# A change to a kernel

A Trainium2 kernel in raw Bass. Each change is traced through the code before it is run; then its result is given, and at the end why.

## The inputs

From the reference program:

~~~python
D_MODEL = 1024
BATCH = 1
SEQ = 512
DEPTH = 1
GRID_W = 64
CTX_LEN = 256
CHUNK = 128
RET_HEADS = 4
RET_DK = 128
RET_DV = 128
ML_HEADS = 4
ML_DH = 128
RET_W = RET_HEADS * RET_DK
RET_VW = RET_HEADS * RET_DV
ML_W = ML_HEADS * ML_DH
N_ML_GATES = 4 * ML_HEADS
FFN_HIDDEN = -((-8 * D_MODEL) // (3 * 256)) * 256
ROPE_BASE = 10000.0
EPS = 1e-6
IN_WIDTHS = (RET_W, RET_W, RET_VW, RET_VW, ML_W, ML_W, ML_W, ML_W, N_ML_GATES, D_MODEL, D_MODEL)
IN_COLS = sum(IN_WIDTHS)
DEPTH_2 = 4
N_MIXERS = 3
N_A = (DEPTH_2 + 2) // 3
N_B = (DEPTH_2 + 1) // 3
N_C = DEPTH_2 // 3
NORM_EPS = 1e-6
Q_BLOCK = 128
NEG_INF = -1e30
MOD_GAIN = 0.5
A_HEADS = 8
A_Q_RANK = 512
A_KV_RANK = 256
A_NOPE = 128
A_ROPE = 64
A_VDIM = 128
A_WIDTH = A_HEADS * A_VDIM
A_IN = A_Q_RANK + A_KV_RANK + A_ROPE + A_WIDTH
B_HEADS = 16
B_KV_HEADS = 4
B_GROUP = B_HEADS // B_KV_HEADS
B_HDIM = 64
B_WINDOW = 128
B_BLOCK = 128
B_WIDTH = B_HEADS * B_HDIM
B_KVW = B_KV_HEADS * B_HDIM
C_WIDTH = D_MODEL
def setup_inputs(seed=0):
    out = dict(first_inputs(seed))
    for name, value in second_inputs(seed + 1).items():
        if name != "x":
            out[name + "_2"] = value
    return out
def setup_inputs(seed=0):
    import zlib
    import numpy as np
    out = dict(_drawn_inputs(seed))
    spreads = {}
    factors = {'norm1_gain': 5.105,
     'norm2_gain': 8.0,
     'g_pre_2': 7.23,
     'g_post_2': 8.0,
     'a_g_q_2': 8.0,
     'a_g_kv_2': 8.0,
     'b_sink_2': 8.0,
     'c_conv_b_2': 5.258,
     'c_f_freq_2': 8.0}
    for name, (base, spread) in spreads.items():
        noise = np.random.default_rng([zlib.crc32(name.encode()), seed]).standard_normal(out[name].shape)
        drawn = base * np.exp(spread * noise) if base else spread * noise
        out[name] = __import__('jax').numpy.asarray(drawn.astype(out[name].dtype))
    for name, factor in factors.items():
        out[name] = (out[name] * factor).astype(out[name].dtype)
    return out
~~~

## The kernel

This version passes the check below. Parts that the changes do not touch are left out, as marked.

~~~python
import math
from collections import deque
from contextlib import ExitStack
import numpy as np
import concourse.bass as bass
from concourse import mybir
F32 = mybir.dt.float32
F32R = mybir.dt.float32r
ALU = mybir.AluOpType
ACT = mybir.ActivationFunctionType
AX = mybir.AxisListType
P = 128
# ... lines 13 to 17 left out
CSEG, XSEG = SEGS[:1], SEGS[1:]
# ... lines 19 to 41 left out
    def of(self, name):
        return self.sem, self.at[name] if self.counted else self.at.get(name, 0)
# ... lines 44 to 61 left out
    def wait_ge(self, sem, n):
        if n > self.top.get(sem.name, 0):
            self.top[sem.name] = n
            if self.engine is not None:
                self.engine.wait_ge(sem, n)
# ... lines 67 to 76 left out
def build_program(nc, I, O):
# ... lines 78 to 85 left out
    act = Signal(sem("act_stage_done"))
    dve = Signal(sem("dve_stage_done"))
    pool = Signal(sem("pool_stage_done"))
# ... lines 89 to 119 left out
    epsc = sb([P, 4], name="eps")
# ... lines 121 to 133 left out
    HH = sb([P, KD, T], F32R, "hh", sH)
    HL = sb([P, KD, T], F32R, "hl", sH)
    H = (HH, HL)
# ... lines 137 to 225 left out
    def stage(kind, *args):
        order.append((kind, args))
# ... lines 228 to 263 left out
    def prepare(lows=True):
# ... lines 265 to 269 left out
        stage("weights", m)
# ... lines 271 to 298 left out
    def condition_two():
        stage("cond2", mods["last"])
        for n in range(4):
            t = tmps.take()
            stage("cond2s", n, t)
# ... lines 304 to 344 left out
                for c, g in enumerate(gs):
                    evac(c)(g)
        return [lambda k=k: step(k) for k in range(nk)]
    class Two:
        def __init__(self, n, wide, nk, rhs, sx, sc, stay=True, early=XSEG, late=CSEG):
            self.n, self.stay = n, stay
            self.main_tiles = [Tile(nk, rhs, sx, early, 0) for _ in range(n)]
            self.ctx_tiles = [Tile(nk, rhs, sc, late, 0) for _ in range(n)]
            self.steps = [(i, k) for k in range(nk) for i in range(wide)] + [(i, k) for i in range(wide, n) for k in range(nk)]
        def main(self, i, k):
            g = self.main_tiles[i]
            if self.stay and (i, k) == self.steps[0]:
                let_go(wt["at"] // 8)
                m = wt["at"] // 8
                held.update(range(m, m + self.n))
                wt["cap"] = min(m + self.n - 1, wt["limit"])
            if k == 0:
                g.banks = [banks.take()]
            block(g, k)
            stage("product", g, k)
        def context(self, i, k):
            g = self.ctx_tiles[i]
            if k == 0:
                g.banks = [banks.take()]
            m, c = g.blocks[k] = self.main_tiles[i].blocks[k]
            wt["cap"] = wt["limit"]
            wt["end"][m] = (g, k)
            stage("product", g, k)
            if c == SLOT - P:
                give(m)
    def play(stages):
        for f in stages:
            f()
    def chunks_of(a, b):
        return [(c0, min(b, c0 + 512)) for c0 in range(a, b, 512)]
    def rms_stages(rid, X, src, a, b, width, nk):
        cs = chunks_of(a, b)
        bk = [banks.take() for _ in cs]
        for k in range(nk):
            t = tmps.take()
            stage("square", rid, X, src[k], k, a, b, t)
            stage("sum_squares", rid, k, nk, cs, bk, t)
            tmps.drop(t)
        R = tmps.take()
        stage("rstd", [(rid, a, b, width, cs, bk, R, (pe, ("sq", rid, nk - 1)))])
        banks.drop(*bk)
        return R
    def norm_stages(gen, src, segs, A_, B_, coef, off, R, rname, hfree):
        prev = None
        for k in range(KD):
            t = tmps.take()
            stage("norm_a", gen, k, src[k], segs, A_, B_, coef, off, R, rname, hfree, t)
            if prev:
                stage("norm_b", gen, prev[0], segs, B_, off, prev[1])
                tmps.drop(prev[1])
            prev = (k, t)
        stage("norm_b", gen, prev[0], segs, B_, off, prev[1], R)
        tmps.drop(prev[1], R)
        return [(dve, ("H", gen, k)) for k in range(KD)]
    b_shift = banks.take()
    cs0, bk0 = chunks_of(0, T), [banks.take() for _ in range(2)]
    banks.drop(b_shift)
    t_cb = [tmps.take() for _ in range(2)]
    R0 = tmps.take()
    tmps.drop(*t_cb)
    stage("begin")
    for k in range(KD):
        t = tmps.take()
        stage("shift", k)
        stage("square", 0, F, [(s_x[k], "x")], k, 0, T, t)
        stage("sum_squares", 0, k, KD, cs0, bk0, t)
        tmps.drop(t)
# ... lines 417 to 422 stand in the diff
    tH = norm_stages(0, [[(s_x[k], "x")] for k in range(KD)], SEGS, (COEF[:, 8:16], COEF[:, 0:8]),
                     (MODC[:, 0:8], MODX[:, 0:8]), (dve, "coef1"), 0, R0, (act, ("rstd", 0)), None)
    h0 = tH
    qr, kr, pp, vbuf = Ring(2), Ring(2), Ring(5), Ring(2)
    SW64 = ((0, 64, 64), (64, 0, 64))
    SW32 = ((0, 32, 32), (32, 0, 32), (64, 96, 32), (96, 64, 32))
    SC = float(P) ** -0.5
    got = {}
    def v_stages(ph, pair):
        def evac(g):
            v = vbuf.take()
            got["v", ph, pair] = v
            for i in range(3):
# ... lines 436 to 443 stand in the diff
        a_, c_ = g.groups[i]
        j, m = tmps.take(), tmps.take()
        stage("rope", g, b, ps[:, b.i, 0:c_ - a_], cs, cs_mark, scale, swap, j, m, name)
        banks.drop(b)
        def turn():
            stage("rope_add", c_ - a_, cs, j, m, name)
            tmps.drop(j)
        def high():
            stage("rope_split", m, c_ - a_, hi, lo, name, free)
        def low():
            stage("rope_split_lo", m, c_ - a_, hi, lo, name)
            tmps.drop(m)
        for n, f in enumerate((turn, high, low)):
            later(f, n)
    def rope_plain(g, i, scale, dst, name, place):
        b = g.banks[i]
        j, m = tmps.take(), tmps.take()
        stage("rope_plain", g, b, ps[:, b.i, :], scale, j, m, dst, name, place)
        banks.drop(b)
        tmps.drop(j, m)
    def kq_stages(ph, h, rot):
        def evac_k(g):
            k = kr.take()
            got["k", ph, h] = k
            stage("evict", g, g.banks[0], ps[:, g.banks[0].i, 0:NC_], K1[:, k.i, 0:NC_], SC, ("kc", ph, h), k)
            banks.drop(g.banks[0])
            if rot:
                rope_plain(g, 1, SC, K1[:, k.i, NC_:T], ("kx", ph, h), k)
            else:
                stage("evict", g, g.banks[1], ps[:, g.banks[1].i, :], K1[:, k.i, NC_:T], SC, ("kx", ph, h), k)
                banks.drop(g.banks[1])
        def evac_q(g):
            q = qr.take()
            got["q", ph, h] = q
            if rot:
                rope_plain(g, 0, 1.0, Q1[:, q.i, :], ("q", ph, h), q)
            else:
                stage("evict", g, g.banks[0], ps[:, g.banks[0].i, :], Q1[:, q.i, :], 1.0, ("q", ph, h), q)
                banks.drop(g.banks[0])
        return tile_stages(KD, H, tH, SEGS, evac_k) + tile_stages(KD, H, tH, XSEG, evac_q)
    def ret_stages(h):
        box = {}
        def step(t):
            if t == 0:
                box["o"] = banks.take()
            if t < 6:
                b, m = banks.take(), tmps.take() if t < 2 else None
                box[t] = (b, m)
                stage("r_score", h, t, got["k", 0, h], got["q", 0, h], b, m)
            if 0 <= t - 1 < 6:
                b, m = box[t - 1]
                p = pp.take()
                box["p", t - 1] = p
                stage("r_weigh", h, t - 1, b, m, p)
                banks.drop(b)
                if m:
                    tmps.drop(m)
            if t == 3 and h < 3:
                stage("decay", h + 1)
            if t >= 2:
                p = box["p", t - 2]
                stage("r_value", h, t - 2, p, box["o"], got["v", 0, h // 2])
                pp.drop(p)
            if t == 7:
                kr.drop(got["k", 0, h])
                qr.drop(got["q", 0, h])
                stage("r_out", h, box["o"])
                banks.drop(box["o"])
                if h % 2:
                    vbuf.drop(got["v", 0, h // 2])
        return [lambda t=t: step(t) for t in range(8)]
# ... lines 515 to 535 left out
    def rg_stages(c):
# ... lines 537 to 541 left out
        return tile_stages(KD, H, tH, XSEG, evac)
    raw_gate = {}
    def mg_stages():
# ... lines 545 to 548 left out
        return tile_stages(KD, H, tH, SEGS, evac)
# ... lines 550 to 664 left out
    def mo_stages(c):
# ... lines 666 to 670 left out
        return tile_stages(KD, H, tH, XSEG, evac)
# ... lines 672 to 697 left out
    play(tile_stages(KD, H, tH, XSEG, first_gates.append))
# ... lines 699 to 703 left out
    play(tile_stages(KD, H, tH, XSEG, first_gates.append))
# ... lines 705 to 710 left out
    for c in range(8):
# ... lines 712 to 716 left out
        if c:
            for _ in range(2):
                play(tile_stages(KD, H, tH, XSEG, u.append))
# ... lines 720 to 741 left out
    for c in range(8):
        play(tile_stages(KD, H, mH, XSEG, ev_out(c), off=NC_, warm=() if c else [(None, 9)]))
# ... lines 744 to 747 left out
    R = rms_stages(1, F, x1, NC_, T, D, KD)
    tH = norm_stages(1, x1, XSEG, (COEF[:, 0:8],), (MODX[:, 24:32],), (dve, "coef2"), NC_, R, (act, ("rstd", 1)), (pe, last_tile["x1"]))
    align()
    entry = {}
    def context_norm(c):
        if c < 4:
# ... lines 754 to 760 left out
            for i in range(2):
                stage("square", (10, 0), F, [(s_ctx, "ctx")], 2 * c + i, 0, NC_, t[i])
            def after():
# ... lines 764 to 766 left out
                if c == 3:
                    entry["R"] = tmps.take()
                    stage("rstd", [((10, 0), 0, NC_, D, CSEG, entry["b"], entry["R"], (pe, ("sq", (10, 0), KD - 1)))])
                    banks.drop(*entry["b"])
            return after
        for k in (2 * c - 8, 2 * c - 7):
            t = tmps.take()
            stage("norm_a", (10, 0), k, [(s_ctx, "ctx")], CSEG, (COEF[:, 40:48],), (MODC[:, 48:56],), (dve, ("coef_in", 0)), 0, entry["R"],
                  (act, ("rstd", (10, 0))), (pe, last_tile["gates"]), t)
# ... lines 776 to 780 left out
    def square_sums(c):
# ... lines 782 to 784 left out
        stage("square", 2, F, [(dve, ("ffn", 1, c))], c, NC_, T, t)
# ... lines 786 to 790 left out
    for half in range(2):
        for jj in range(11):
            u = []
            for _ in range(2):
                play(tile_stages(KD, H, tH, XSEG, u.append, off=NC_, warm=() if half or jj or u else [(None, 18)]))
# ... lines 796 to 819 left out
    def first_in(evac):
# ... lines 821 to 823 left out
        R = tmps.take()
        stage("rstd", [((10, NC_), NC_, T, D, XSEG, bk[0], R, (pe, "gain_sum"))])
# ... lines 826 to 829 left out
        first = Two(3, 3, KD, H, sc, sx, True, CSEG, XSEG)
        for n, (i, k) in enumerate(first.steps):
            first.main(i, k)
# ... lines 833 to 836 left out
        for k in range(KD):
            t = tmps.take()
            stage("norm_a", (10, NC_), k, [(dve, ("ffn", 1, k))], XSEG, (COEF[:, 32:40],), (MODX[:, 48:56],), (dve, "coef_gain"), 0, R,
                  (act, ("rstd", (10, NC_))), (pe, last_tile["gates"]), t)
# ... lines 841 to 844 left out
            if k == 4:
                for i in range(3):
                    evac(i)(first.main_tiles[i])
        stage("norm_b", (10, NC_), prev[0], XSEG, (MODX[:, 48:56],), 0, prev[1], R)
        tmps.drop(prev[1], R)
        first.ctx_tiles[0].warm = [(None, 8)]
        for n, (i, k) in enumerate(first.steps):
            first.context(i, k)
            if n % KD == KD - 1:
                ahead(min(wt["at"] // 8 + AHEAD, wt["limit"]))
        h_done[0] = {a: (dve, ("H", (10, a), KD - 1)) for a in (0, NC_)}
        for i in range(3):
            evac(i)(first.ctx_tiles[i])
        stage("rope2_in")
        def final():
            yield
            R = tmps.take()
            stage("rstd", [(2, NC_, T, D, XSEG, bk[1], R, (pe, "plain_sum"))])
# ... lines 863 to 892 left out
    def layer_out(l, tO, att_end):
        src = out_begin(l, tO, att_end, XSEG)
        ja, sums = tmps.take(), {}
        for k in range(KD):
            stage("fetch_x", l, k, NC_, T, att_end)
            play(tile_stages(KD, H, src, XSEG, lambda g, k=k: out_evac(l, k, g, att_end, ja, sums), warm=() if k else [(None, 9)]))
        bk, R = [banks.take()], tmps.take()
        stage("out_sum", l, XSEG, bk, ja, sums[NC_])
        stage("rstd", [(("out", l, NC_), NC_, T, D, XSEG, bk, R, (pe, ("osum", l, NC_)))])
# ... lines 902 to 908 left out
    def cross(before, l, first, leave, n):
# ... lines 910 to 923 left out
        for k in range(2):
            stage("fetch_x", q, k, 0, T, att_end)
            play(tile_stages(KD, H, src, SEGS, lambda g, k=k: out_evac(q, k, g, att_end, ja, sums), warm=() if k else [(None, 9)]))
        last = Two(6, 0, KD, H, src, src)
# ... lines 928 to 933 left out
        R = tmps.take()
# ... lines 935 to 948 left out
        stage("rstd", [root_of(NC_, T, bx)])
        banks.drop(*bx)
        idle = banks.take()
        def new(k, a, b):
            stage("out_add", q, k, a, b, R, k == KD - 1 and a == 0)
            t = tmps.take()
            stage("square", (10 + l, a), F, [(dve, ("xn", q, k, a))], k, a, b, t)
# ... lines 956 to 978 left out
        stage("rstd", [((10 + l, NC_), NC_, T, D, XSEG, bx, Rn, (pe, ("sq", (10 + l, NC_), KD - 1))), root_of(0, NC_, bc)])
# ... lines 980 to 984 left out
        def norm(a, b, k, t):
            A_, B_, hfree = at[a]
            stage("norm_a", (10 + l, a), k, [(dve, ("xn", q, k, a))], ((a, b),), (A_,), (B_,), (dve, ("coef_in", l)), 0, Rn,
                  (act, ("rstd", (10 + l, a))), hfree, t)
# ... lines 989 to 992 left out
        for k in range(KD):
            t = tmps.take()
            norm(NC_, T, k, t)
            square = new(k, 0, NC_)
# ... lines 997 to 1003 left out
            for i in range(3):
                first.main(i, k)
            sum_new(k, 0, NC_, bc, square)
# ... lines 1007 to 1009 left out
        h_done[l] = {a: (dve, ("H", (10 + l, a), KD - 1)) for a in (0, NC_)}
        for k in range(KD):
            stage("park", l, k, 0, NC_, [(dve, ("xn", q, k, 0))])
        stage("rstd", [((10 + l, 0), 0, NC_, D, CSEG, bc, Rn, (pe, ("sq", (10 + l, 0), KD - 1)))])
        banks.drop(*bc)
        pump(3)
        for i in range(3):
            leave(i)(first.main_tiles[i])
# ... lines 1018 to 1026 left out
    def normed(l):
        sx, sc = ([(dve, ("H", (10 + l, a), k)) for k in range(KD)] for a in (NC_, 0))
# ... lines 1029 to 1036 left out
    class Attend:
        def __init__(self, ptr):
            self.ptr, self.before, self.chunk, self.nt, self.n = ptr, None, None, 0, 0
            self.rests, self.first, self.side = deque(), [], [0, 0]
# ... lines 1041 to 1044 left out
        def later(self, f, n=0):
            if self.before is None:
                self.first.append(f)
# ... lines 1048 to 1051 left out
        def begin(self):
            for f in self.first:
                f()
            self.first = []
# ... lines 1056 to 1157 left out
    def mla(l, j, enter, with_ctx, att_free):
# ... lines 1159 to 1166 left out
        def latent_squares(base, nk, segs):
            a, b = segs[0][0], segs[-1][1]
            t = [tmps.take() for _ in range(nk)]
            for k in range(nk):
                stage("square", ("lat", l, base), CQ[:, base:base + nk], [(act, ("cq", l, base + k, x)) for x, _ in segs], k, a, b, t[k])
            return t
        def latent_norm(base, nk, segs, width, gain, squares):
# ... lines 1174 to 1179 left out
            R = tmps.take()
            stage("rstd", [(rid, a, b, width, cs, bk, R, (pe, ("sq", rid, nk - 1)))])
# ... lines 1182 to 1194 left out
        play(tile_stages(KD, H, tH, gr, cq(3)))
        squares = latent_squares(0, 4, gr)
        play(tile_stages(KD, H, tH, SEGS, cq(4)))
# ... lines 1198 to 1201 left out
        play(tile_stages(KD, H, tH, SEGS, cq(5)))
# ... lines 1203 to 1205 left out
        play(tile_stages(KD, H, tH, SEGS, ev_kr))
# ... lines 1207 to 1213 left out
        for c in range(8):
            play(tile_stages(KD, H, tH, gr, gate(c)))
# ... lines 1216 to 1228 left out
        def make_v(pair):
            def evac(g):
                v = vb.take()
                b2["v", pair] = v
                for i in range(3):
                    stage("evict", g, g.banks[i], ps[:, g.banks[i].i, :], V2[:, v.i, 2 * i:2 * i + 2, :].rearrange("p a b -> p (a b)"),
                          1.0, ("v2", l, pair, i), (v, free))
                    banks.drop(g.banks[i])
            play(tile_stages(2, CKP, tk, None, evac, tok=6, at=att.spare(), pumps=0))
        def make_qr(pair):
            def evac(g):
                q = qrb.take()
                b2["qr", pair] = q
                for i, (a, b) in enumerate(g.groups):
                    stacked(g, i, QR[:, q.i, :, :], ("qr" if a == NC_ else "qrc", l, pair), (q, free), att.later)
            play(tile_stages(4, CQP, tq, gr, evac, warm=() if pair else [(None, 9)], at=att.spare()[2 - len(gr):2], pumps=0))
# ... lines 1245 to 1264 left out
        def attend_head(h):
            between = beside_head(h)
            for q0, n, k1 in ((2, 2, T), (0, 1, NC_)):
# ... lines 1268 to 1270 left out
                for i in range(n):
                    end = i == n - 1 and (q0 == 0 or not with_ctx)
                    v, q = b2["v", h // 2], b2["qr", h // 2]
                    att.push({"l": l, "kind": "mla", "h": h, "qt": q0 + 2 * i, "qts": (q0 + 2 * i, q0 + 2 * i + 1), "k1": k1, "i": i,
                              "keys": list(range(k1 // P)), "box": bx, "done": i == n - 1, "q0": q0, "n": n, "pair": h // 2,
# ... lines 1276 to 1286 left out
        att.begin()
# ... lines 1288 to 1294 left out
    def two_in(before, l, evac):
        sx, sc, tH = normed(l)
        first = Two(6, 3, KD, H, sx, sc)
        cross(before, l, first, evac, 6)
        for i, k in first.steps[3 * KD:]:
            first.main(i, k)
            if k == KD - 1:
                pump()
                evac(i)(first.main_tiles[i])
        for n, (i, k) in enumerate(first.steps):
            first.context(i, k)
            if n % KD == KD - 1:
                ahead(min(wt["at"] // 8 + AHEAD, wt["limit"]))
            if k == KD - 1:
                evac(i)(first.ctx_tiles[i])
# ... lines 1310 to 1312 left out
    def swa(l, before, att_free):
# ... lines 1314 to 1316 left out
        play(tile_stages(KD, H, tH, SEGS, silu_evac(l, 6)))
        stage("setup2", t)
        tmps.drop(t)
        play(tile_stages(KD, H, tH, SEGS, silu_evac(l, 7)))
# ... lines 1321 to 1325 left out
        def make_v():
# ... lines 1327 to 1330 left out
            play(tile_stages(KD, H, tH, None, evac, tok=6, at=(5, 6, 7)))
        def make_k(n):
# ... lines 1333 to 1342 left out
            play(tile_stages(KD, H, tH, SEGS, evac, at=att.spare()[1:][::-1], pumps=0))
        def make_q(n):
# ... lines 1345 to 1350 left out
            play(tile_stages(KD, H, tH, SEGS, evac, at=att.spare()[0:2], pumps=0))
        def attend_tile(tile):
            q, k = b2["q2", tile], b2["kg", tile // 2]
            for q0 in (2, 4, 0):
                bx = {}
                for i in range(2):
# ... lines 1357 to 1361 left out
                    att.push({"l": l, "kind": "swa", "h": tile, "qt": qt, "i": i, "keys": keys, "box": bx, "done": i == 1, "q0": q0, "n": 2,
                              "pair": 0, "v": V4[:, :, tile // 2 * P:tile // 2 * P + P], "q": Q2[:, q.i, :, :], "k": [KG[x][:, k.i, :] for x in range(2)],
# ... lines 1364 to 1376 left out
        att.begin()
# ... lines 1378 to 1390 left out
    SPECTRA = (4, 1, 5, 2, 6, 3, 7)
# ... lines 1392 to 1399 left out
    def hyena(l, before, att_free):
        plain.update(i for i, x in enumerate(tiles) if isinstance(x, tuple) and x[0] in ("long", "short"))
# ... lines 1402 to 1438 left out
        for base in range(6, 24, 6):
            for c in range(6):
                if base in nets and c in (0, 3):
                    next(nets[base])
                play(tile_stages(KD, H, tH, SEGS, conv(base + c)))
# ... lines 1444 to 1548 left out
        first = spectra(0, SPECTRA[0])
        for c in range(8):
            play(tile_stages(KD, H, tH, SEGS, gate(c)))
            if c < 6:
                for _ in range(2):
                    next(first)
        assert next(first, 1) == 1
# ... lines 1556 to 1605 left out
    before = mla(0, 0, enter_0, True, start_free)
    before = swa(1, before, tail(0))
    before = hyena(2, before, tail(1))
    def enter_3(gr, cq):
        first = Two(3, 3, KD, H, *normed(3)[:2], False)
        cross(before, 3, first, cq, 6)
        return normed(3)[2], None
    before = mla(3, 1, enter_3, False, tail(2))
# ... lines 1614 to 1632 left out
    def tensor_program(e, w):
# ... lines 1634 to 1689 left out
        def product(g, k):
# ... lines 1691 to 1694 left out
            for (a, b), p in zip(g.groups, g.banks):
                if k == 0:
                    w.wait_ge(*emptied(p))
                R = (g.rhs[0][:, k, a - g.off:b - g.off], g.rhs[1][:, k, a - g.off:b - g.off])
                x = mm3(ps[:, p.i, 0:b - a], L, R, k == 0, k == g.nk - 1)
            done(x, g, k, k == g.nk - 1)
        def tokens(g, k):
# ... lines 1702 to 1704 left out
            R = weights_at(g, k, 2)
# ... lines 1706 to 1843 left out
        def value(u, c, n, p):
# ... lines 1845 to 1849 left out
            for q in range(n):
                kt = u["keys"][2 * c + q]
                w.wait_ge(*act.of(("v2", l, u["pair"], kt // 2)))
# ... lines 1853 to 1908 left out
            for g in range(2):
                for k in range(nk):
                    z = 512 * k + 256 * g
                    x = e.matmul(ps[:, bk.i, 256 * g:256 * g + 256], table("fwd", seg, g, k, f * P, f * P + P), ZT[seg][:, z:z + 256],
                                 start=k == 0, stop=k == nk - 1)
            x.then_inc(*pe.up(("fwd", m, o, f)))
        def inverse(m, o, f, seg, ib):
            n = SEG[seg][1]
            h, nt = n // 2, n // P
            w.wait_ge(*dve.of(("y", m, o, f)))
            w.wait_ge(*s_tab[2 * seg + 1].of(("inv", seg)))
            y = YR[seg][f % 2]
            for c in range(2):
                if f == 0:
                    wait_all(w, ib)
                for g in range(2):
                    first = g == 0 and (seg == 1 or c == 0)
                    last = g == 1 and (seg == 1 or c == 1)
                    x = e.matmul(inv_at(n, ib, c)[:, h * g:h * g + h], y[:, 256 * g + P * c:256 * g + P * c + P], table("inv", seg, g, f, 0, h),
                                 start=f == 0 and first, stop=f == nt - 1 and last)
            x.then_inc(*pe.up(("inv", m, o, f)))
        do = {"shift": shift, "zeros": zeros, "sum_squares": sum_squares, "gain_sum": gain_sum, "plain_sum": plain_sum, "product": product, "tokens": tokens, "r_score": r_score, "r_value": r_value,
              "head_sum": head_sum, "ml_cols": ml_cols, "ml_max": ml_max, "m_score": m_score, "m_value": m_value, "ml_floors": ml_floors, "m_den": m_den, "m_row": m_row,
              "out_sum": out_sum, "score": score, "turn": turn, "value": value, "net_in": net_in, "net_2": net_2, "filter": filter_,
              "tab": tab, "z_turn": z_turn, "forward": forward, "inverse": inverse}
        for kind, args in order:
            if kind in do:
                do[kind](*args)
    def scalar_program(e, w):
        A = e.activation
        def begin():
            e.dma_start(CC[:, 0:16], I["cc1"]).then_inc(*s_cc.up("cc", by=16))
            e.dma_start(cols[:, :], I["cols"]).then_inc(*s_cols.up("cols", by=16))
            for k in range(KD):
                e.dma_start(F[:, k, :], I["x1"][k]).then_inc(*s_x[k].up("x", by=16))
            for m in range(NR):
                e.dma_start(raw[:, m, :], wall[m]).then_inc(*s_raw[m].up(m, by=16))
            w.wait_ge(*pool.of("ones"))
            A(onesr[:, :], ones[:, :], ACT.Copy)
            A(zeror[:, :], ones[:, :], ACT.Copy, scale=0.0).then_inc(*act.up("zeror"))
            w.wait_ge(*s_cc.of("cc"))
            A(CC[:, 16:32], CC[:, 0:16], ACT.Tanh, scale=0.5).then_inc(*act.up("cc"))
            w.wait_ge(*s_cb.of("cb1"))
            for n in range(4):
                if n >= 2:
                    w.wait_ge(*dve.of(("cb1", n - 2)))
                A(TMP[:, t_cb[n % 2].i, 0:512], cb[:, n // 2, 512 * (n % 2):512 * (n % 2) + 512], ACT.Tanh, scale=0.5).then_inc(*act.up(("cb1", n)))
        def square(rid, X, src, k, a, b, t):
            wait_all(w, src, t)
            A(TMP[:, t.i, a:b], X[:, k, a:b], ACT.Square).then_inc(*act.up(("sq", rid, k)))
        def rstd(items):
            for rid, a, b, width, cs, bk, R, summed_ in items:
                wait_all(w, summed_, R)
                w.wait_ge(*pool.of("eps"))
                for (c0, c1), p in zip(cs, bk):
                    A(TMP[:, R.i, c0:c1], ps[:, p.i, 0:c1 - c0], ACT.Ln, scale=1.0 / width,
                      bias=epsc[:, 2:3] if rid == (10, NC_) else epsc[:, 0:1]).then_inc(*act.up(("ln", rid, c0), p))
            for rid, a, b, width, cs, bk, R, summed_ in items:
                for c0, c1 in cs:
                    w.wait_ge(*act.of(("ln", rid, c0)))
                A(TMP[:, R.i, a:b], TMP[:, R.i, a:b], ACT.Exp, scale=-0.5).then_inc(*act.up(("rstd", rid)))
        def norm_a(gen, k, src, segs, A_, B_, coef, off, R, rname, hfree, t):
            wait_all(w, hfree, coef)
            for s, (a, b) in enumerate(segs):
                w.wait_ge(*dve.of(("na", gen, k, s)))
                A(HH[:, k, a - off:b - off], TMP[:, t.i, a:b], ACT.Identity, bias=B_[s][:, k:k + 1]).then_inc(*act.up(("hh", gen, k, s)))
        def weights(m):
            if m in plain:
                return
            wait_all(w, slot_free.get(m))
            w.wait_ge(*s_raw[m % NR].of(m))
# ... lines 1980 to 1991 stand in the diff
            A(TMP[:, t.i, 0:512], cb[:, n // 2, 512 * (n % 2):512 * (n % 2) + 512], ACT.Tanh, scale=0.5).then_inc(*act.up(("cb2", n)))
        def split(g, b, src, hi, lo, scale, name, place, extra=None):
            wait_all(w, (pe, g), place, extra)
            A(hi, src, ACT.Copy, scale=1.0 if scale is None else scale).then_inc(*act.up(name))
        def rope(g, b, src, cs, cs_mark, scale, swap, j, m, name):
            wait_all(w, (pe, g), m)
            A(TMP[:, m.i, 0:src.shape[1]], src, ACT.Copy).then_inc(*act.up(("rope", name), b))
        def rope_split(m, n, hi, lo, name, free):
            wait_all(w, (dve, ("roped", name)), free)
            A(hi, TMP[:, m.i, 0:n], ACT.Copy).then_inc(*act.up(name))
        def evict(g, b, src, dst, scale, name, place):
            wait_all(w, (pe, g), place)
            A(dst, src, ACT.Copy, scale=scale).then_inc(*act.up(name, b))
        def rope_plain(g, b, src, scale, j, m, dst, name, place):
            wait_all(w, (pe, g), j)
            for d, s, c in SW64:
                x = A(TMP[d:d + c, j.i, 0:NX], src[s:s + c, :], ACT.Copy, scale=scale)
            x.then_inc(*act.up(("rot", name)))
        def decay(h):
            WDS = WD2[:, h % 2, :]
            w.wait_ge(*s_wd.of("rel"))
            w.wait_ge(*dve.of("lg"))
            if h >= 2:
                w.wait_ge(*dve.of(("p", 0, h - 2, 5)))
            lf, lb = LG[:, h:h + 1], LG[:, 4 + h:5 + h]
            A(WDS[:, 0:640], REL[:, 0:640], ACT.Exp, scale=lb).then_inc(*act.up(("wd0", h)))
            A(WDS[:, 640:1408], REL[:, 640:1408], ACT.Exp, scale=lf).then_inc(*act.up(("wd1", h)))
            A(WDS[:, 1408:1536], REL[:, 1408:1536], ACT.Exp, scale=lb).then_inc(*act.up(("wd2", h)))
        def r_out(h, o):
            wait_all(w, (pe, ("r_value", h, 5)), h0)
            A(F[:, h, 0:NX], ps[:, o.i, :], ACT.Copy).then_inc(*act.up(("r_out", h), o))
        def head_sq(f, scale, src, j):
            wait_all(w, src, j)
            A(TMP[:, j.i, 0:NX], F[:, f, 0:NX], ACT.Square, scale=scale).then_inc(*act.up(("hsq", f)))
        def head_rstd(fs, rs, bk):
            for f in fs:
                wait_all(w, (pe, ("hsq", f)), rs[f])
                A(TMP[:, rs[f].i, 0:NX], ps[:, bk[f].i, :], ACT.Ln, scale=1.0 / P, bias=epsc[:, 0:1]).then_inc(*act.up(("hln", f), bk[f]))
            for f in fs:
                w.wait_ge(*act.of(("hln", f)))
                A(TMP[:, rs[f].i, 0:NX], TMP[:, rs[f].i, 0:NX], ACT.Exp, scale=-0.5).then_inc(*act.up(("rstd", ("hn", f))))
        def ret_gate(c, g, b, t):
            wait_all(w, (pe, g), t)
            A(TMP[:, t.i, 0:NX], ps[:, b.i, :], ACT.Tanh, scale=0.5).then_inc(*act.up(("rg", c)))
        def gates(g, bk, t):
            wait_all(w, (pe, g), t)
            for i, (a, b) in enumerate(SEGS):
                A(TMP[:, t.i, a:b], ps[:, bk[i].i, 0:b - a], ACT.Identity, bias=col("gate_b")).then_inc(*act.up(("gates", i), bk[i]))
        def ml_logf(rt, i, lf):
            w.wait_ge(*act.of(("gates", 0)))
            w.wait_ge(*act.of(("gates", 1)))
            wait_all(w, i)
            A(TMP[:, i.i, :], TMP[:, rt.i, :], ACT.Abs).then_inc(*act.up("lf0"))
            w.wait_ge(*act.of("lf0"))
            A(TMP[:, i.i, :], TMP[:, i.i, :], ACT.Exp, scale=-1.0).then_inc(*act.up("lf1"))
            w.wait_ge(*act.of("lf1"))
            A(TMP[:, i.i, :], TMP[:, i.i, :], ACT.Ln, bias=epsc[:, 1:2]).then_inc(*act.up("lf2"))
        def ml_cols(bk):
            w.wait_ge(*dve.of("ml_bm"))
            A(BC[:, :], BC[:, :], ACT.Exp, scale=-1.0).then_inc(*act.up("ml_floor"))
        def ml_max(h, d, b):
            w.wait_ge(*pe.of(("ml_max", h, d)))
            if h >= 2:
                for t in (4, 5):
                    w.wait_ge(*act.of(("me", h - 2, t, d)))
                    w.wait_ge(*dve.of(("me", h - 2, t, d)))
            else:
                wait_all(w, wd_free)
            A(MBB[:, h % 2, d, :], ps[:, b.i, :], ACT.Copy).then_inc(*act.up(("mb", h, d), b))
        def m_score(h, t, d, kb, qb, b, m, span):
            c0, c1, dg = span
# ... lines 2063 to 2141 left out
            A(PT[:, p.i, 0:256 * n], ps[:, b.i, 0:256 * n], ACT.Copy).then_inc(*act.up(("pt", u["l"], u["h"], u["qt"], c), b))
        def stack(g, src, dst, name, free):
            wait_all(w, (pe, g) if g else (dve, ("roped", name)), free)
            for s in range(2):
                x = A(dst[0:64, s, :], src[64 * s:64 * s + 64, :], ACT.Copy)
            x.then_inc(*act.up(name))
        def v_twice(l, g, b, i, free):
            wait_all(w, (pe, g), free)
            for d in range(2):
                out = V4[:, 2 * i:2 * i + 2, :].rearrange("p a (h d c) -> p (a h) d c", h=4, d=2)[:, :, d, :]
                x = A(out, ps[:, b.i, :].rearrange("p (a c) -> p a c", c=64), ACT.Copy)
            x.then_inc(*act.up(("v2", l, 0, i), b))
        def o_split(l, k, a, b, src, att_end):
            wait_all(w, src, att_end)
            A(HH[:, k, a:b], F[:, k, a:b], ACT.Copy).then_inc(*act.up(("o", l, k)))
        def out_take(l, k, a, b, g, j, att_end):
            wait_all(w, (pe, g), (dve, ("o", l, k)))
            for (c0, c1), p in zip(g.groups, g.banks):
                A(F[:, k, c0:c1], ps[:, p.i, 0:c1 - c0], ACT.Copy).then_inc(*act.up(("oc", l, k, c0), p))
            for c0, c1 in g.groups:
                w.wait_ge(*act.of(("oc", l, k, c0)))
            wait_all(w, j)
            A(TMP[:, j.i, a:b], F[:, k, a:b], ACT.Square).then_inc(*act.up(("osq", l, k, a)))
        def sine(a, n_, bk, n, i, j):
            w.wait_ge(*dve.of(("sine", a, n_)))
            A(TMP[0:64, j.i, 0:n], TMP[0:64, i.i, 0:n], ACT.Sin).then_inc(*act.up(("sine", a, n_), i))
        def net_split(a, n, j, free):
            wait_all(w, (act, ("sine", a, 2)), free)
            for half in range(2):
                for r in range(2):
                    for odd in range(2):
                        x = A(H2[int(a > 0)][half][64 * r:64 * r + 64, odd * (n // 2):(odd + 1) * (n // 2)], TMP[0:64, j.i, odd:n:2],
                              ACT.Copy, scale=1.0 - 2.0 * half * (1 - r))
            x.then_inc(*act.up(("net", a), j))
        def conv3(c, g, t):
            cw, _ = CAT["conv_w"]
            wait_all(w, (pe, g), t)
            for (a, b), p in zip(g.groups, g.banks):
                A(TMP[:, t.i, a:b], ps[:, p.i, 0:b - a], ACT.Identity, scale=cols[:, cw + 24 + c:cw + 25 + c],
                  bias=col("conv_b", c)).then_inc(*act.up(("cv", c, a)))
        def filter_(m, half_, k, nt, bk, t, p, free):
            wait_all(w, (s_del[p.i], m), (s_tc, "tc"), t)
            A(TMP[:, t.i, 0:256], DEL[p.i][:, :], ACT.Exp, scale=TC[:, (2 if m < 4 else 0) + k:(3 if m < 4 else 1) + k]).then_inc(*act.up(("dec", m, half_, k)))
        def kf(m, half_, b, nt, seg, bk, kf_, place, t, free):
            wait_all(w, (pe, ("tab", m, half_, b)), t)
            out, src = TMP[:, t.i, 0:512], ps[:, bk[0].i, :]
            if half_ == 0:
                x = A(out, src, ACT.Copy, scale=0.5 / SEG[seg][1])
            else:
                x = A(out, src, ACT.Identity, scale=col("sig", 1 - seg))
            x.then_inc(*act.up(("ke", m, half_, b)))
        def tables_fill(seg):
            n = SEG[seg][1]
            h = n // 2
            w.wait_ge(*dve.of("signs"))
            for name, nk, nb in (("fwd", h // P, 1), ("inv", 1, h // P)):
                w.wait_ge(*s_tab[2 * seg + (name == "inv")].of((name, seg)))
                for g in range(2):
                    for k in range(nk if name == "fwd" else nb):
                        for odd in range(2):
                            if name == "fwd":
                                dst, src = table(name, seg, g, k, h, n), table(name, seg, 1 - g, k, 0, h)
                            else:
                                dst, src = table(name, seg, g, k + nb, 0, h), table(name, seg, 1 - g, k, 0, h)
                            i = int((g == 1) != (odd == 0))
                            x = A(dst[:, odd:h:2], src[:, odd:h:2], ACT.Identity, scale=SG[:, i:i + 1])
            x.then_inc(*act.up(("tables", seg)))
        def conv_out(m, o, n, seg, q, s0, gs, ib, t):
            wait_all(w, (pe, ("inv", m, o, n // P - 1)), t)
            h = n // 2
            for c in range(2):
                A(TMP[:, t.i, h * c:h * c + h], inv_at(n, ib, c)[:, h:n], ACT.Copy).then_inc(*act.up(("odd", m, o, c)))
# ... lines 2214 to 2220 stand in the diff
              "merge_split": merge_split, "ffn_gate": ffn_gate, "ffn_split": ffn_split, "setup2": setup2, "cq": cq, "rope_raw": rope_raw,
              "raw_copy": raw_copy, "silu": silu, "half": half, "exp": exp, "turn": turn, "stack": stack, "v_twice": v_twice, "o_split": o_split, "out_take": out_take,
              "sine": sine, "net_split": net_split, "conv3": conv3, "filter": filter_, "kf": kf, "tables_fill": tables_fill, "z_turn": z_turn, "conv_out": conv_out}
        for kind, args in order:
            if kind in do:
                do[kind](*args)
    def vector_program(e, w):
        TT, TS, STT = e.tensor_tensor, e.tensor_scalar, e.scalar_tensor_tensor
        def modulate(buf, c, both, junk_free, last):
            if junk_free:
                w.wait_ge(*dve.of(junk_free))
            x = e.tensor_tensor_reduce(junk[:, :], buf, cb[:, 0, :], 1.0, 0.0, ALU.mult, ALU.add, MODX[:, c:c + 1])
            if not both:
                return x.then_inc(*dve.up(("junk", c), *last))
            x.then_inc(*dve.up(("junk", c)))
            w.wait_ge(*dve.of(("junk", c)))
            return e.tensor_tensor_reduce(buf, buf, cb[:, 1, :], 1.0, 0.0, ALU.mult, ALU.add, MODC[:, c:c + 1]).then_inc(*dve.up(("modc", c), *last))
        def begin():
            w.wait_ge(*act.of("cc"))
            STT(CC[:, 16:32], CC[:, 16:32], 1.0, CC[:, 0:16], ALU.add, ALU.mult).then_inc(*dve.up("cc0"))
            w.wait_ge(*dve.of("cc0"))
            TS(CC[:, 16:32], CC[:, 16:32], 0.5, None, ALU.mult).then_inc(*dve.up("cc"))
            for n in range(4):
                c = cb[:, n // 2, 512 * (n % 2):512 * (n % 2) + 512]
                t = TMP[:, t_cb[n % 2].i, 0:512]
                w.wait_ge(*act.of(("cb1", n)))
                STT(t, t, 1.0, c, ALU.add, ALU.mult).then_inc(*dve.up(("cb0", n)))
                w.wait_ge(*dve.of(("cb0", n)))
                TS(c, t, 0.5, None, ALU.mult).then_inc(*dve.up(("cb1", n), *([t_cb[n % 2]] if n > 1 else [])))
        def early(k):
            i = (2 * k + 1) % NE
            w.wait_ge(*s_early[i].of(("early", 2 * k + 1)))
            if k == 0:
                w.wait_ge(*dve.of(("cb1", 3)))
            modulate(EARLY[:, i, :], 8 + k, True, ("junk", 7 + k) if k else None, [("early", 2 * k + 1)])
        def mod(j, c, slot, both):
            w.wait_ge(*s_mod[slot.i].of(j))
            if j >= 48:
                w.wait_ge(*dve.of(("cb2", 3)))
            modulate(mraw[:, slot.i, :], c, both, ("junk", c - 1), [("mod", j), slot])
        def modsum(key, j, c0, bias, both):
            w.wait_ge(*dve.of(("mod", j)))
            x = TT(MODX[:, c0:c0 + 8], MODX[:, c0:c0 + 8], bias, ALU.add)
            if both:
                x = TT(MODC[:, c0:c0 + 8], MODC[:, c0:c0 + 8], bias, ALU.add)
            x.then_inc(*dve.up(("modsum", key)))
        def cond2s(n, t):
            c = cb[:, n // 2, 512 * (n % 2):512 * (n % 2) + 512]
            x = TMP[:, t.i, 0:512]
            w.wait_ge(*act.of(("cb2", n)))
            STT(x, x, 1.0, c, ALU.add, ALU.mult).then_inc(*dve.up(("cb2s", n)))
            w.wait_ge(*dve.of(("cb2s", n)))
            TS(c, x, 0.5, None, ALU.mult).then_inc(*dve.up(("cb2", n), t))
        def coef1():
            w.wait_ge(*s_cols.of("cols"))
            w.wait_ge(*pe.of(("shift", 7)))
            pb = ps[:, b_shift.i, 0:16].rearrange("p (k c) -> p k c", c=2)
            TT(MODX[:, 0:8], pb[:, :, 0], cols[:, ba:ba + 8], ALU.add)
            TT(MODC[:, 0:8], pb[:, :, 1], cols[:, ba:ba + 8], ALU.add).then_inc(*dve.up("sh1", b_shift))
            w.wait_ge(*dve.of(("early", 15)))
            TT(MODX[:, 8:16], MODX[:, 8:16], cols[:, ba + 8:ba + 16], ALU.add)
            TT(MODC[:, 8:16], MODC[:, 8:16], cols[:, ba + 8:ba + 16], ALU.add).then_inc(*dve.up("sc1"))
            w.wait_ge(*dve.of("sc1"))
            STT(COEF[:, 0:8], MODX[:, 8:16], 1.0, col("g1", 0, 8), ALU.add, ALU.mult)
            STT(COEF[:, 8:16], MODC[:, 8:16], 1.0, col("g1", 0, 8), ALU.add, ALU.mult).then_inc(*dve.up("coef1"))
            w.wait_ge(*dve.of("coef1"))
            w.wait_ge(*act.of("lg2"))
            STT(LG, col("decay", 0, 8), 0.0, LGT, ALU.min, ALU.subtract).then_inc(*dve.up("lg"))
        def norm_a(gen, k, src, segs, A_, B_, coef, off, R, rname, hfree, t):
            wait_all(w, src, coef, rname, t)
            for s, (a, b) in enumerate(segs):
                x = STT(TMP[:, t.i, a:b], F[:, k, a:b], A_[s][:, k:k + 1], TMP[:, R.i, a:b], ALU.mult, ALU.mult)
                x.then_inc(*dve.up(("na", gen, k, s)))
        def norm_b(gen, k, segs, B_, off, t, *last):
            for s, (a, b) in enumerate(segs):
# ... lines 2296 to 2298 left out
                if s == len(segs) - 1:
                    x.then_inc(*dve.up(("H", gen, k), t, *last))
# ... lines 2301 to 2357 left out
        def head_scale(f, scale, i):
            w.wait_ge(*act.of(("rstd", ("hn", f))))
# ... lines 2360 to 2504 left out
        def ffn_out(half, c, g, b):
            wait_all(w, (pe, g), (dve, ("ffn", 0, c) if half else ("x1", c)), (dve, ("H", 1, 7)))
            STT(F[:, c, NC_:T], ps[:, b.i, :], MODX[:, 40 + c:41 + c], F[:, c, NC_:T], ALU.mult, ALU.add).then_inc(*dve.up(("ffn", half, c), b))
        def final_gain(k, R, last):
            w.wait_ge(*act.of(("rstd", 2)))
            w.wait_ge(*dve.of(("ffn", 1, k)))
            w.wait_ge(*dve.of(("H", (10, NC_), k)))
# ... lines 2512 to 2553 left out
        def out_add(l, k, a, b, R, last):
            c = 48 + 32 * l + (8 if a == 0 else 0)
            w.wait_ge(*act.of(("rstd", ("out", l, a))))
# ... lines 2557 to 2570 left out
        def latent(l, k, a, b, gain, R, rid, segs, last):
            w.wait_ge(*act.of(("rstd", rid)))
# ... lines 2573 to 2724 left out
        do = {"begin": begin, "early": early, "mod": mod, "modsum": modsum, "cond2s": cond2s, "coef1": coef1, "norm_a": norm_a,
# ... lines 2726 to 2734 left out
        for kind, args in order:
            if kind in do:
                do[kind](*args)
    def pool_program(e, w):
        def begin():
# ... lines 2740 to 2743 left out
            e.memset(epsc[:, 1:2], 1.0).then_inc(*pool.up("eps"))
# ... lines 2745 to 2795 left out
        do = {"begin": begin, "early": early, "cond2": cond2, "decay": decay, "ctx_in": ctx_in, "residual1": residual1, "mask_in": mask_in, "park": park,
              "fw_in": fw_in, "conv3_park": conv3_park, "fold": fold}
        for kind, args in order:
            if kind in do:
                do[kind](*args)
    def sync_program(e, w):
        def begin():
# ... lines 2803 to 2806 left out
        def coef1():
            w.wait_ge(*dve.of(("early", 15)))
            e.dma_start(CS[:, :, :], I["rope1"]).then_inc(*s_cs.up("cs", by=16))
            e.dma_start(MASK[:, :], I["mask"]).then_inc(*s_mask.up("mask", by=16))
        def weights(m):
# ... lines 2812 to 2890 left out
        do = {"begin": begin, "coef1": coef1, "weights": weights, "mod": mod, "rope2_in": rope2_in, "rope": rope, "fetch_x": fetch_x, "out": out,
              "net_in": net_in, "w3_in": w3_in, "u_in": u_in, "tables_in": tables_in}
        for kind, args in order:
            if kind in do:
                do[kind](*args)
# ... lines 2896 to 2945 left out
def wide_blocks(w, nk, tiles):
    k = w.reshape(nk, P, -1)
    first = np.stack([k[:, :, c:c + P] for c in tiles[:3]], 1).reshape(-1, P, P)
    return [first] + weight_blocks(w, nk, tiles[3:])
# ... lines 2950 to 3128 left out
~~~

## The check

Each version is built for the chip and then run in the instruction-level simulator with its race detector on. The run must end, and the outputs must be finite and agree with the reference within bounds. A version can fail by a data race, a semaphore race, a deadlock, NaN or inf, wrong values, a read of memory that it has not written, or a refusal by the build. The simulator fills memory that was never written with NaN and refuses most reads of bytes that still belong to an earlier tile.

## Change 1, to the kernel above

~~~diff
--- before.py
+++ after.py
@@ -417,6 +417,7 @@
         stage("early", k)
         if k in (3, 5, 7):
             prepare()
+    stage("decays")
     stage("rstd", [(0, 0, T, D, cs0, bk0, R0, (pe, ("sq", 0, 7)))])
     banks.drop(*bk0)
     stage("coef1")
@@ -436,8 +437,7 @@
                 stage("evict", g, g.banks[i], ps[:, g.banks[i].i, :], V1[:, v.i, 2 * i:2 * i + 2, :].rearrange("p a b -> p (a b)"),
                       1.0, ("v", ph, pair, i), v)
                 banks.drop(g.banks[i])
-        first = [(None, 12), ((act, ("rstd", 0)), 12), ((dve, ("H", 0, 0)), 8), ((dve, ("H", 0, 2)), 8), ((dve, ("H", 0, 4)), 8),
-                 ((dve, ("H", 0, 6)), 8)] if (ph, pair) == (0, 0) else ()
+        first = [(None, 12), ((act, ("rstd", 0)), 12)] if (ph, pair) == (0, 0) else ()
         return tile_stages(KD, H, tH, None, evac, tok=6, warm=first)
     def rope_stages(g, i, cs, cs_mark, scale, swap, hi, lo, name, free, later):
         b = g.banks[i]
@@ -1980,12 +1980,13 @@
             i, last = slot_of[m]
             wait_all(w, last)
             A(WSLOT[i][0], raw[:, m % NR, :], ACT.Copy).then_inc(*whi.up(m))
-        def coef1():
+        def decays():
             w.wait_ge(*s_cols.of("cols"))
             A(LGT, col("decay", 0, 8), ACT.Abs).then_inc(*act.up("lg0"))
             w.wait_ge(*act.of("lg0"))
             A(LGT, LGT, ACT.Exp, scale=-1.0).then_inc(*act.up("lg1"))
             w.wait_ge(*act.of("lg1"))
+            w.wait_ge(*pool.of("eps"))
             A(LGT, LGT, ACT.Ln, bias=epsc[:, 1:2]).then_inc(*act.up("lg2"))
         def cond2s(n, t):
             wait_all(w, (s_cb, "cb2"), t)
@@ -2214,7 +2215,7 @@
         def z_turn(m, o, k, n, bk, sl, seg):
             w.wait_ge(*pe.of(("zt", m, o, k)))
             A(ZT[seg][:, 512 * k:512 * k + 512], ps[:, bk.i, :], ACT.Copy).then_inc(*act.up(("z", m, o, k), bk))
-        do = {"begin": begin, "square": square, "rstd": rstd, "norm_a": norm_a, "weights": weights, "coef1": coef1, "cond2s": cond2s,
+        do = {"begin": begin, "square": square, "rstd": rstd, "norm_a": norm_a, "weights": weights, "decays": decays, "cond2s": cond2s,
               "split": split, "rope": rope, "rope_split": rope_split, "evict": evict, "rope_plain": rope_plain, "decay": decay, "r_out": r_out,
               "head_sq": head_sq, "head_rstd": head_rstd, "ret_gate": ret_gate, "gates": gates, "ml_logf": ml_logf, "ml_cols": ml_cols, "ml_max": ml_max,
               "m_score": m_score, "m_row": m_row, "ml_gate": ml_gate, "y_split": y_split, "merge": merge,
~~~

### Trace

1. The hunks in order.
   - Hunk 1 adds `stage("decays")` after the k loop of shift/square/sum_squares and before `stage("rstd", [(0, ...)])`.
   - Hunk 2 cuts the list `first` from six warm entries to two: `(None, 12)` and `((act, ("rstd", 0)), 12)`. It touches only PE filler matmuls before the first v tile.
   - Hunk 3 renames the scalar handler `coef1` to `decays` and adds `w.wait_ge(*pool.of("eps"))` before the Ln that reads `epsc[:, 1:2]`. It touches LGT, cols, epsc and act_stage_done.
   - Hunk 4 swaps the key `"coef1"` for `"decays"` in the scalar `do` table.

2. Who consumes each stage name? `for kind, args in order: if kind in do` skips unknown kinds. The printed parts of the vector and sync tables keep `"coef1"`, and `stage("coef1")` remains. Scalar now ignores "coef1" and runs "decays" once. The printed pool table holds neither name, and the tensor table holds neither. The LGT chain therefore still runs exactly once.

3. Scalar order before: rstd(0) (Ln on two chunks, Exp), then lg0, lg1, lg2. After: lg0, lg1, lg2, then rstd(0). The increments on `act` are made by one in-order engine, and `act.up(...)` names its counts as the program is generated. The printed `of` returns `self.at[name]` when counted. Could a consumer hold a stale number? Names such as `("rstd", 0)` and `"lg2"` are resolved by key, so the counts shift together. No printed line hard-codes a value.

4. Can a count be met by a different instruction? ScalarE is strict FIFO, and all these increments sit on engine ACTIVATEs. Reordering whole stages within that queue keeps increments monotone in program order.

5. New wait position: does `w.wait_ge(*s_cols.of("cols"))` now block rstd? The cols DMA is issued in scalar `begin`, the second instruction, before any wait, so it completes independently of later scalar work. `pool.of("eps")` comes from `e.memset(epsc[:, 1:2], 1.0).then_inc(*pool.up("eps"))` in pool `begin`, which needs nothing from decays among the printed lines; lines 2740 to 2743 are left out. Scalar `rstd` already waits on the same mark, so no new dependence is created.

6. Was the eps wait needed? Previously rstd(0), earlier in the queue, waited for it. With decays first, the Ln reads `epsc[:, 1:2]`, and the mark is attached to the memset that writes those bytes. The later rstd wait is dropped by the `top` filter, yet the earlier wait on the same queue still covers it. `epsc[:, 0:1]` and `[:, 2:3]` are written in left-out lines; rstd relied on this same mark for them. The wait has merely moved earlier in the queue.

7. LGT chain: Abs reads cols and writes LGT; `act.of("lg0")` precedes Exp; `act.of("lg1")` precedes Ln. Each same-engine read after write is fenced. The reader is vector coef1: `w.wait_ge(*act.of("lg2"))` before `STT(LG, ...)`. Vector increments "lg" and the scalar `decay` handler waits for `dve.of("lg")`. Does LGT alias memory still in use earlier? Its declaration is left out; only its name is visible, and the move is past rstd(0) alone, which writes TMP[R0] and reads ps banks bk0.

8. Vector coef1 waits on lg2, while rstd(0) is now later. Does decays wait on vector? No: it waits on cols, act and pool only. No cycle arises. norm_a on vector waits rname `(act, ("rstd", 0))`, whose own wait is `(pe, ("sq", 0, 7))`; PE sum_squares wait for scalar squares, queued before decays. That chain is acyclic.

9. Does the filter in `wait_ge` suppress something wrongly? If vector waits lg2 and then rstd 0, the second count is now higher, so it is emitted. Formerly rstd's count was lower than lg2's, so that wait could be filtered after coef1. Now it is a real wait with the correct count. Conversely, did any reader use lg2 to cover rstd? norm_a carries rname itself, and PE warm names `("rstd", 0)` explicitly.

10. Warm cut: the removed entries carried waits on H 0, 2, 4 and 6 of gen 0 before the first products. Do the real products still wait for H? `tile_stages(KD, H, tH, None, evac, tok=6, warm=first)` passes tH, the list `(dve, ("H", gen, k))` for each k. The token body's wait lines (1702 to 1704) are left out, but other tiles with `warm=()` depend on the same rhs marks, and H 7 never had a warm entry, so a wait must exist there, likely one per k. Where do fillers write? That handler is left out; fewer fillers write no new place. The `(None, 12)` entry stays first.

11. Numerics: the formulas for LGT and rstd are unchanged. The Ln/Exp order changes only values' timing. Each ACTIVATE keeps its function, and table loads are placed by the compiler back end, as the Trainium skill's page "ScalarE: Activation LUTs" states.

12. The riskiest new access is the Ln reading `epsc[:, 1:2]` ahead of rstd; the added `pool.of("eps")` closes it. The dropped H warm waits are covered by tH. The forecast is a pass, with residual doubt in the unseen tokens and LGT lines.

Verdict before the run: it passes the check (chance of passing: 93 in 100).

### Result

The version passed the check. It also gave the right result on a Trainium2 chip.

## Why change 1 passed

A near version failed with a data race:

~~~text
RaceCondition: Single-core race (core 0)
READ(eps_19) without proper synchronization with prior op WRITE(eps_19) which is Pool instruction #9, but this READ is only synchronized with Pool instructions through #5.
Prior Instruction I-1290 :  PL Memset out=[dt.float32@eps_19_set+1:[[4, 128], [1, 1]]] mode=Const constant=1065353216  update:S[pool_stage_done]++1
Current Instruction I-1666 : ACT Activation wait:S[act_stage_done]>=16 out=[dt.float32@coef_15_set+16:[[160, 128], [1, 8]]] in=[dt.float32@coef_15_set+16:[[160, 128], [1, 8]], dt.float32@eps_19_set+1:[[4, 128], [1, 1]], 1, 0] func=ActivationFunctionType.Ln  update:S[act_stage_done]++1
~~~

From that version to this one:

~~~diff
--- before.py
+++ after.py
@@ -1987,4 +1987,5 @@
             A(LGT, LGT, ACT.Exp, scale=-1.0).then_inc(*act.up("lg1"))
             w.wait_ge(*act.of("lg1"))
+            w.wait_ge(*pool.of("eps"))
             A(LGT, LGT, ACT.Ln, bias=epsc[:, 1:2]).then_inc(*act.up("lg2"))
         def cond2s(n, t):
~~~

The change moves the LGT chain ahead of `stage("rstd", [(0, ...)])` on the scalar queue. Its last step, `A(LGT, LGT, ACT.Ln, bias=epsc[:, 1:2])`, reads a constant that the Pool engine writes with `e.memset(epsc[:, 1:2], 1.0).then_inc(*pool.up("eps"))`. In the kernel before the change, `rstd` ran first on that queue, and its `w.wait_ge(*pool.of("eps"))` covered the Ln that followed. With the order turned round, the wait comes too late unless `decays` has its own, which is the added `w.wait_ge(*pool.of("eps"))`.

The near version differs by that one line. Its message names the pair: Memset I-1290, writing eps at offset 1 with constant 1065353216 (1.0 in fp32), Pool instruction #9, against Activation I-1666, func Ln, output in coef at +16, 8 columns wide. The reader waits only on `act_stage_done` >= 16 and is synchronized with Pool through #5. The rule comes from the message and the code: a read on one engine needs a wait that covers the other engine's write.

By their form, the dropped warm entries took away only filler matmuls and the waits before them (the lines that run them are left out); this run passed without them. `tH` is still passed to `tile_stages`; the lines that wait on it are left out.

The trace in hindsight. The forecast was right. Step 6 decided it: the Ln would read `epsc[:, 1:2]` before any wait on "eps", and the added line closes that; the near version's race confirms it. Step 9 holds: vector `coef1` waits for "lg2" before its last instruction, and the first `norm_a` follows it directly in the stage order, so its wait on `("rstd", 0)`, once the lower count and filtered, now has the higher count and is emitted. Step 10 inferred the waits on H from left-out lines, and steps 5, 6 and 7 noted left-out lines for `begin`, `epsc` and LGT; the pass settles these in the simulator, and the chip run gave the right result.

To carry over. When a stage moves ahead of another on the same engine's queue, list the waits of the stage it overtakes and check that each buffer the moved stage reads from another engine, here a constant column set by a Pool memset, is still covered by a wait before the read.
